# A change to a kernel

A Trainium2 kernel in Tile. Each change is traced through the code before it is run; then its result is given, and at the end why.

## The inputs

From the reference program:

~~~python
D_MODEL = 1024
BATCH = 1
SEQ = 256
DEPTH = 2
CHUNK = 64
Q_BLOCK = 128
EPS = 1e-6
MAX_OFFSET = 4096
HG_HEADS = 4
HG_DK = 128
HG_DV = 128
HG_WIDTH = HG_HEADS * HG_DV
MLA_HEADS = 8
MLA_NOPE = 64
MLA_ROPE = 32
MLA_V = 64
MLA_Q_LORA = 384
MLA_KV_LORA = 256
MLA_DQK = MLA_NOPE + MLA_ROPE
MLA_WIDTH = MLA_HEADS * MLA_V
ROPE_BASE = 10000.0
N_EXPERTS = 16
N_GROUPS = 4
EXPERTS_PER_GROUP = N_EXPERTS // N_GROUPS
TOPK_GROUPS = 1
TOP_K = 2
D_EXPERT = 512
IN_SIZES = (HG_HEADS * HG_DK,
            HG_HEADS * HG_DK,
            HG_HEADS * HG_DV,
            HG_WIDTH,
            MLA_Q_LORA,
            MLA_KV_LORA,
            MLA_ROPE,
            2 * D_MODEL)
IN_COLS = int(sum(IN_SIZES))
IN_SPLITS = tuple(int(v) for v in np.cumsum(IN_SIZES)[:-1])
GRID_W = 64
CTX_LEN = 256
N_MIXERS = 4
BLOCK = 128
WINDOW = 128
WIN_HEADS = 16
WIN_KV = 4
WIN_HD = 64
AX_HEADS = 8
AX_KV = 2
AX_HD = 128
ML_HEADS = 4
ML_DK = 128
ML_DV = 256
ML_CHUNK = 128
D_FF = 2816
def setup_inputs(seed=0):
    out = dict(first_inputs(seed))
    for name, value in second_inputs(seed + 1).items():
        if name != "x":
            out[name + "_2"] = value
    return out
def setup_inputs(seed=0):
    import zlib
    import numpy as np
    out = dict(_drawn_inputs(seed))
    spreads = {}
    factors = {'norm1_g': 3.889,
     'hg_lb_logits': 3.277,
     'hg_norm_g': 3.274,
     'q_norm_g': 3.676,
     'kv_norm_g': 5.863,
     'win_q_norm_2': 8.0,
     'win_k_norm_2': 8.0,
     'win_sink_2': 8.0}
    for name, (base, spread) in spreads.items():
        noise = np.random.default_rng([zlib.crc32(name.encode()), seed]).standard_normal(out[name].shape)
        drawn = base * np.exp(spread * noise) if base else spread * noise
        out[name] = jnp.asarray(drawn.astype(out[name].dtype))
    for name, factor in factors.items():
        out[name] = (out[name] * factor).astype(out[name].dtype)
    return out
~~~

## The kernel

This version passes the check below. Parts that the changes do not touch are left out, as marked.

~~~python
from contextlib import ExitStack, contextmanager, nullcontext
import numpy as np
import concourse.bass as bass
import concourse.tile as tile
from concourse import mybir
from concourse._compat import with_exitstack
F32 = mybir.dt.float32
F32R = mybir.dt.float32r
BF = mybir.dt.bfloat16
I32 = mybir.dt.int32
AF = mybir.ActivationFunctionType
OP = mybir.AluOpType
AX = mybir.AxisListType
PSUM = bass.MemoryType.PSUM
D = 1024
T = 256
KD = D // 128
EPS = 1e-6
NE = 16
SL = 64
FF = 2816
NEG = -1e30
CLAMP = -40.0
HALVES = 23
_CONST_PARTS = {}
PLAN = {"tm0.first": 4}
# ... lines 27 to 34 left out
    def put(name, a):
        a = np.asarray(a, f32).reshape(128, -1)
        if which != (2 if name in ("bd64", "swap", "cosw", "sinw", "band") else 1 if name in ("levels", "scan") else 0):
            return
        at = sum(x.shape[1] for x in parts)
        _CONST_PARTS[name] = (at, a.shape[1])
        parts.append(a)
# ... lines 42 to 53 left out
        same = p[:, None] // m == p[None, :] // m
# ... lines 55 to 70 left out
_TABLES = {n: _tables(i) for i, n in enumerate(("tables", "tables1", "tables2"))}
_ROWS = [
# ... lines 73 to 84 left out
def tile_kernel(ctx, tc, A, out, dbg=None, stop=None):
    nc = tc.nc
    uid = [0]
    def nm(p="t"):
        uid[0] += 1
        return f"{p}_{uid[0]}"
    def pool(name, bufs=1, space=None, es=ctx):
        kw = dict(name=name, bufs=bufs)
        if space is not None:
            kw["space"] = space
        return es.enter_context(tc.tile_pool(reuse_waits="tile", **kw))
    def dump(name, ap):
        if dbg and name in dbg:
            nc.sync.dma_start(dbg[name], ap)
    const = pool("const")
    ring = pool("ring", bufs=6)
    def ctile(shape, dt=F32, name=None):
        n = name or nm("c")
        return const.tile(shape, dt, name=n, tag=n)
    V, S, G, PE = nc.vector, nc.scalar, nc.gpsimd, nc.tensor
    @contextmanager
    def early(n):
        p = tc.cur_priority
        tc.cur_priority = p - n
        yield
        tc.cur_priority = p
    rings = []
    def wtile(kc, n):
        assert kc * n <= 2048
        use = rings.pop(0)
        rings.append(use)
        return use.tile([128, kc, n], F32, name=nm("w"), tag="w")
    def widen(es, n):
        ext = pool(nm("ringx"), n, es=es)
        rings.extend([ext] * n)
        es.callback(lambda: [rings.remove(ext) for _ in range(n)])
    def load_w(src, r0, kc, c0, n, q=None):
        w = wtile(kc, n)
        (q or nc.sync).dma_start(w, src[r0:r0 + kc * 128, c0:c0 + n].rearrange("(k p) n -> p k n", p=128))
        return w
    rings.extend([ring] * 6)
    cst = ctile([128, _TABLES["tables"].shape[1]], name="cst")
    def C(name):
        a, n = _CONST_PARTS[name]
        return cst[:, a:a + n]
# ... lines 130 to 142 left out
        at = 0
# ... lines 144 to 156 left out
    first = [tp.tile([128, 128], F32, name=f"stage{i}") for i in range(2)]
    for i in range(2):
        stage_rows(i, first[i], nc.scalar)
    posi = tp.tile([128, T], I32, name="posi")
# ... lines 161 to 165 left out
    def later_rows():
        nc.sync.dma_start(rbias, A["router_bias"][None, :].to_broadcast([128, NE]))
        nc.sync.dma_start(sink, A["win_sink_2"].to_broadcast([128, 16]))
        for j in range(2):
            nc.sync.dma_start(wrt[:, :, NE * j:NE * j + NE], A["w_router"].rearrange("(k p) e -> p k e", p=128))
        for j, n in enumerate(("win_q_norm_2", "win_k_norm_2")):
            for h in range(2):
                nc.sync.dma_start(wnorm[64 * h:64 * h + 64, j:j + 1], A[n].rearrange("o d -> d o"))
    ident = C("ident")
# ... lines 175 to 183 left out
    def col(name, j=0):
        return colr(name, j, 1)
    def colr(name, j, n):
        return cols[:, stage[name] + j:stage[name] + j + n]
    def conv_col(l, tap, n):
        return col("ffn_conv_2:0", (l * 3 + tap) * 44 + n)
    def sigmoid_(dst, x):
        S.activation(dst, x, AF.Exp, scale=-1.0)
        S.activation(dst, dst, AF.Ln, bias=1.0)
        S.activation(dst, dst, AF.Exp, scale=-1.0)
    flip = [0]
    def evac(dst, src):
        flip[0] ^= 1
        if flip[0]:
            V.tensor_copy(dst, src)
        else:
            S.copy(dst, src)
    def exp_ln_tables():
        tc.keep_in_program_order(S.preload_act_table_set("natural_log_exp_and_others"))
    exp_ln_tables()
    SLOTS = 4
# ... lines 205 to 207 left out
    def put_cols(pp, i, st):
        n, c0 = stage[i]
        ps = pp.tile([128, 512], F32, name=nm("ps"), tag="ps")
        PE.transpose(ps[:, :n], st[:n], ident[:n, :n])
        evac(cols[:, c0:c0 + n], ps[:, :n])
# ... lines 213 to 219 left out
    for b, at, v in ((0, SLOTS - 1, 0), (1, SLOTS - 1, 1), (1, SLOTS + 15, 2)):
        V.tensor_copy(crep[b][:, :, at], cact[:, 8 * v:8 * v + 8])
    for t in range(2):
        for g in range(2):
            ps = par.tile([128, 512], F32, name=nm("ps"), tag="ps")
# ... lines 225 to 231 left out
    with tp_es:
        ang = tp.tile([128, T], F32, name="ang")
        n_ = tp.tile([128, T], F32, name="n_")
        r_ = tp.tile([128, T], F32, name="r_")
# ... lines 236 to 238 left out
        V.tensor_scalar(n_, n_, 12582912.0, None, op0=OP.add)
        V.tensor_scalar(n_, n_, 12582912.0, None, op0=OP.subtract)
# ... lines 241 to 280 left out
    def ada_init(key):
        m = Obj()
        m.t = ctile([128, 2, 48], name=f"mod{key}")
        mods[key] = m
        return m
    def ada_group(key, j0, n, P, sp):
# ... lines 287 to 291 left out
        ps = P.tile([128, 512], F32, name=nm("ps"), tag="ad")
# ... lines 293 to 297 left out
        a = sp.tile([128, 512], F32, name=nm("a"), tag="adas")
        S.copy(a, ps)
        p2 = P.tile([128, 4, 128], F32, name=nm("ps"), tag="ad")
# ... lines 301 to 303 left out
        for v in range(2 if blk else 1):
            r = sp.tile([128, SLOTS, 4], F32, name=nm("ar"), tag="adar")
# ... lines 306 to 308 left out
    def mod(key, part, k, v=0):
        assert (key, 2 * part + k // 4) in done
        return mods[key].t[:, v, 8 * part + k:8 * part + k + 1]
    def gain(key, part, gname, goff, name, v=0):
        assert {(key, 2 * part), (key, 2 * part + 1)} <= done
        t = ctile([128, KD], name=name)
        V.scalar_tensor_tensor(t, mods[key].t[:, v, 8 * part:8 * part + 8], 1.0, colr(gname, goff, KD), op0=OP.add,
                               op1=OP.mult)
        return t
    def rstd_of(sumps, n, dst):
        S.activation(dst, sumps, AF.Ln, scale=1.0 / n, bias=epsc[:dst.shape[0]])
        S.activation(dst, dst, AF.Exp, scale=-0.5)
    def after_square(ins):
        if tables_left[0]:
            tables_left[0] = False
            with tc.issue_after(ins.ins):
                exp_ln_tables()
    def norm_stats(x, pp, sp, also):
        ps = pp.tile([128, 512], F32, name=nm("ps"), tag="ps")
        for k in range(KD):
            sq = sp.tile([128, T], F32, name=nm("sq"), tag="sq")
            after_square(S.activation(sq, x[:, k], AF.Square))
            also(k)
            PE.matmul(ps[:, :T], ones, sq, start=(k == 0), stop=(k == KD - 1))
        r = sp.tile([128, T], F32, name=nm("rs"), tag="rs", bufs=1)
        rstd_of(ps[:, :T], D, r)
        return r
    def split_act(hi, lo, src, lo_eng=None):
        S.copy(hi, src)
        (lo_eng or V).tensor_tensor(lo, src, hi.bitcast(F32), OP.subtract)
    def norm_split(x, gn, sh, pp, sp, w, hh=None, hl=None, before=None, late=None):
# ... lines 340 to 353 left out
        else:
            ps = pp.tile([128, 2, T], F32, name=nm("ps"), tag="ps")
            for k in range(KD):
                sq = sp.tile([128, 2, T], F32, name=nm("sq"), tag="sq")
# ... lines 358 to 362 left out
            r1 = sp.tile([128, T], F32, name=nm("r1"), tag="r1", bufs=1)
            r = sp.tile([128, T], F32, name=nm("rs"), tag="rs", bufs=1)
# ... lines 365 to 379 left out
    def pair(hlp, shape):
        n = int(np.prod(shape))
        assert n <= 1024
        r = []
        for p in ("hi", "lo"):
            t = hlp.tile([128, 1024], F32R, name=nm(p), tag="hl")[:, :n]
            if len(shape) > 1:
                names = "abcd"[:len(shape)]
                t = t.rearrange("p (%s) -> p %s" % (" ".join(names), " ".join(names)), **dict(zip(names, shape)))
            r.append(t)
        return r
    def split_to(hi, lo, raw, lo_eng=None):
        S.copy(hi, raw)
        (lo_eng or V).tensor_tensor(lo, raw, hi.bitcast(F32), OP.subtract)
    def split_w(raw, hlp, kc, widths=(128, 128), engs=(V, G)):
        r, at = [], 0
        for i, n in enumerate(widths):
            hi, lo = pair(hlp, (kc, n))
            split_to(hi, lo, raw[:, :, at:at + n], engs[i])
            r.append((hi, lo))
            at += n
        return r
    def act(hi, lo):
        return (lambda k: hi[:, k]), (lambda k: lo[:, k])
    def mm3(ps, wh, wl, ah, al, start, stop):
        PE.matmul(ps, wh, ah, start=start, stop=False, skip_group_check=True)
        PE.matmul(ps, wh, al, start=False, stop=False, skip_group_check=True)
        PE.matmul(ps, wl, ah, start=False, stop=stop, skip_group_check=True)
    def dense2(pp, ws, a, kc, k0=0, tag="mm"):
        ps = pp.tile([128, 2, T], F32, name=nm("mm"), tag=tag)
        for k in range(kc):
            for b, (wh, wl) in enumerate(ws):
                n = wh.shape[2]
                mm3(ps[:n, b], wh[:, k0 + k], wl[:, k0 + k], a[0](k), a[1](k), k == 0 and b == 0, k == kc - 1)
        return ps
    def dense_tok(pp, ws, hh, hl):
        ps = pp.tile([128, 2, 256], F32, name=nm("mm"), tag="mm")
        for k in range(KD):
            wh, wl = ws[k // 4]
            for t in range(2):
                ts = slice(128 * t, 128 * t + 128)
                mm3(ps[:, t], hh[:, k, ts], hl[:, k, ts], wh[:, k % 4], wl[:, k % 4], k == 0 and t == 0, k == KD - 1)
        return ps
    def weave(steps, fillers):
        fillers = list(fillers)
        for _ in steps:
            if fillers:
                fillers.pop(0)()
        for f in fillers:
            f()
    def token_mix(l):
        key = (0, l)
        with ExitStack() as es:
# ... lines 433 to 437 left out
            class SP:
                def tile(self, shape, dt, name=None, tag=None, bufs=None, bufs_=bufs):
                    tag = {"sq": "t1", "rs": "t1", "adas": "ad", "s2": "t2", "p": "t2", "pT": "t2", "adar": "sm"}.get(tag, tag)
                    return sp_.tile(shape, dt, name=name, tag=tag, bufs=bufs_[tag])
            sp = SP()
            pp = pool("tmp", 1, PSUM, es)
            def H(shape=(128, 2, T), dt=F32):
                return half.tile(list(shape), dt, name=nm("half"), tag="half")
            class PP:
                def tile(self, shape, dt, name=None, tag=None):
                    return pp.tile(shape, dt, name=name, tag=tag, bufs={"ps": 1, "ad": 1, "mm": 3, "lv": 2, "o": 1}[tag])
            P = PP()
            cst1 = hp.tile([128, _TABLES["tables1"].shape[1]], F32, name="cst1")
            def C(name):
                a, n = _CONST_PARTS[name]
                return cst1[:, a:a + n]
            def flat(x):
                return x.rearrange("p a b -> p (a b)")
            def bc2(x):
                return x[:, None, :].to_broadcast([x.shape[0], 2, T])
            def ada(site):
                ada_fill(f"tm{l}.{site}", P, sp)
            hh = hp.tile([128, KD, T], F32R, name="hh")
            hl = hp.tile([128, KD, T], F32R, name="hl")
            w_in = A["w_in"][l]
            pre = []
            def gn1():
                return gain(key, 1, "norm1_g", 8 * l, f"gn1_{l}")
            def first_mods():
                ada("first")
                pre.append(split_w(load_w(w_in, 0, 8, 512, 256), hlp, 8))
                return gn1()
# ... lines 470 to 481 left out
            def proj(c0, s, engs=(V, V)):
                w = pre.pop() if pre else split_w(load_w(w_in, 0, 8, c0 + 256 * s, 256), hlp, 8, engs=engs)
                return dense2(P, w, h, 8)
            R = [Obj() for _ in range(2)]
# ... lines 486 to 527 left out
            def value(s):
                r = R[s]
                raw = load_w(w_in, 0, 8, 1024 + 256 * s, 256)
                ws = []
                for i in range(2):
                    ws.append(pair(hlp, (4, 256)))
                    split_to(*ws[-1], raw[:, 4 * i:4 * i + 4])
                ps = dense_tok(P, ws, hh, hl)
                r.vt = H((128, 2, 256))
                S.copy(r.vt, ps)
                ada(f"i{s}")
            def gate(s):
                r = R[s]
                r.og = H()
                V.tensor_scalar(r.og, proj(1536, s), CLAMP, None, op0=OP.max)
                ada(f"g{s}")
                sg = H()
                sigmoid_(sg, r.og)
                V.tensor_tensor(r.og, r.og, sg, OP.mult)
                for i in range(2):
                    V.tensor_scalar(r.og[:, i], r.og[:, i], col("hg_norm_g", 4 * l + 2 * s + i), None, op0=OP.mult)
            def states(s):
                r = R[s]
                ps = P.tile([128, 2, 2, 128], F32, name=nm("ps"), tag="ps")
# ... lines 552 to 557 left out
                r.st3 = sp.tile([128, 2, 128], F32, name=nm("st3"), tag="st3")
                at_ = [P.tile([128, 4, 128], F32, name=nm("lv"), tag="lv") for _ in range(2)]
# ... lines 560 to 569 left out
            def decays(s):
                r = R[s]
                r.Z = []
                for m in (2, 4, 8, 16, 32, 64):
                    z = sp.tile([128, 2, T], F32, name=nm("z"), tag="z")
# ... lines 575 to 583 left out
            def recur(s):
                r = R[s]
                po = P.tile([128, 2, T], F32, name=nm("o"), tag="o")
                for i in range(2):
                    for t in range(2):
                        ts = slice(128 * t, 128 * t + 128)
                        mk = sp.tile([128, 7, 128], F32, name=nm("mk"), tag="mk")
                        for j0, j1 in ((0, 4), (4, 7)):
                            ps = P.tile([128, 4, 128], F32, name=nm("lv"), tag="lv")
# ... lines 593 to 596 left out
                        at = sp.tile([128, 128], F32, name=nm("at"), tag="at")
# ... lines 598 to 606 left out
                s2 = sp.tile([128, 2, T], F32, name=nm("s2"), tag="s2")
                S.activation(s2, po, AF.Square)
                pn = P.tile([128, 2, T], F32, name=nm("ps"), tag="ps")
# ... lines 610 to 618 left out
            def latent(ps, e, g):
                s_ = sp.tile([128, T], F32, name=nm("sq"), tag="sq")
                S.activation(s_, ps, AF.Square)
                squares.append(s_)
                hi, lo = lat[0][-1][:, e], lat[1][-1][:, e]
                S.activation(hi, ps, AF.Identity, scale=g)
                V.scalar_tensor_tensor(lo, ps, g, hi.bitcast(F32), op0=OP.mult, op1=OP.subtract)
            def latents(s):
                ps = proj(2048, s, (V, V))
                for x in lat:
                    x.append(H(dt=F32R))
                for e in range(2):
                    j = 2 * s + e
                    latent(ps[:, e], e, col("q_norm_g", 3 * l + j) if j < 3 else col("kv_norm_g", 2 * l))
                ada(f"l{s}")
            M = Obj()
            def rope_key():
# ... lines 636 to 643 left out
                kpe = sp.tile([128, T], F32, name=nm("kpe"), tag="kpe")
                t1 = sp.tile([128, 2, T], F32, name=nm("kp1"), tag="s2")
# ... lines 646 to 649 left out
                pq = P.tile([128, 2, T], F32, name=nm("ps"), tag="ps")
                for j in range(5):
                    PE.matmul(pq[:, j // 3], ones, squares[j], start=(j == 0), stop=(j in (2, 4)), skip_group_check=True)
                M.rq = sp.tile([128, 2, T], F32, name=nm("rq"), tag="rq")
                rstd_of(pq[:, 0], 384, M.rq[:, 0])
                rstd_of(pq[:, 1], 256, M.rq[:, 1])
                M.tb = sp.tile([128, T], F32, name=nm("tb"), tag="tb")
# ... lines 657 to 666 left out
            def queries(s):
                hi, lo = pair(hlp, (3, 2, 128))
                for d0, s0, n in ((0, 0, 96), (96, 80, 16), (112, 64, 16)):
                    split_to(hi[:, :, :, d0:d0 + n], lo[:, :, :, d0:d0 + n], M.rqs[s // 2][:, :, 2 * (s % 2):2 * (s % 2) + 2, s0:s0 + n])
                ps = dense2(P, [(hi[:, :, e], lo[:, :, e]) for e in range(2)], ca, 3)
                M.qx[s] = H()
                V.tensor_tensor(M.qx[s], ps, bc2(M.tb), OP.mult)
            def keys_values():
# ... lines 675 to 688 left out
                pr = P.tile([128, 2, 128], F32, name=nm("ps"), tag="ps")
                for t in range(2):
                    PE.transpose(pr[:, t], M.rq[:, 1, 128 * t:128 * t + 128], ident)
                rc = sp.tile([128, 2], F32, name=nm("rc"), tag="sm")
# ... lines 693 to 697 left out
                for t in range(2):
                    ts = slice(128 * t, 128 * t + 128)
                    ps = P.tile([128, 512], F32, name=nm("mm"), tag="mm")
# ... lines 701 to 708 left out
            def attend():
                for hb in range(4):
                    ada(f"a{hb}")
                    po = P.tile([128, 2, T], F32, name=nm("o"), tag="o")
                    pts = []
                    for e in range(2):
                        ps = P.tile([128, 512], F32, name=nm("lv"), tag="lv")
                        sm = sp.tile([128, 8], F32, name=nm("sm"), tag="sm")
                        p_ = sp.tile([128, 384], F32, name=nm("p"), tag="p")
# ... lines 718 to 731 left out
                    for e in range(2):
                        hd = 2 * hb + e
                        pt = P.tile([128, 512], F32, name=nm("ps"), tag="ps")
                        for j in range(3):
                            PE.transpose(pt[:, 128 * j:128 * j + 128], pts[e][:, 128 * j:128 * j + 128], ident)
                        pT = sp.tile([128, 384], F32, name=nm("pT"), tag="pT")
# ... lines 738 to 746 left out
            def branch_gate(n, j):
                ps = proj(2720 + 1024 * j, n, (V, G))
                x_ = sig[n, j] = H()
                V.tensor_scalar(x_, ps, CLAMP, None, op0=OP.max)
                sigmoid_(x_, x_)
            def steps(f, *a):
                return lambda: f(*a)
# ... lines 754 to 798 left out
    def moe(l):
        key = (0, l)
        with ExitStack() as es:
# ... lines 802 to 805 left out
            def ps_(tag="gu", shape=(128, 512)):
                return pp.tile(list(shape), F32, name=nm("ps"), tag=tag, bufs={"gu": 2, "t": 1, "y": 1, "yT": 1}[tag])
            class PP:
                def tile(self, shape, dt, name=None, tag=None):
                    return ps_("gu")
            P = PP()
            hf = mp.tile([128, KD, T], F32, name="hf", tag="b8", bufs=1)
# ... lines 813 to 819 left out
            lgs = sp.tile([128, T], F32, name=nm("lgs"), tag="sq")
# ... lines 821 to 824 left out
            rt = mp.tile([128, 9, 2, NE], F32, name="rt")
# ... lines 826 to 831 left out
            gt = mp.tile([128, 9, 8], F32, name="gt")
# ... lines 833 to 843 left out
            mx = mp.tile([128, 4, 2], F32, name="mx")
            def bc(x, n):
                return x[:, :, None].to_broadcast([128, 2, n])
            def first_max(dst, v, wt, n):
                V.tensor_reduce(mx[:, 0], v, axis=AX.X, op=OP.max)
                V.tensor_tensor(dst, v, bc(mx[:, 0], n), OP.is_equal)
                V.tensor_tensor(dst, dst, wt[:, None, :].to_broadcast([128, 2, n]), OP.mult)
                V.tensor_reduce(mx[:, 1], dst, axis=AX.X, op=OP.max)
                V.tensor_tensor(dst, dst, bc(mx[:, 1], n), OP.is_equal)
# ... lines 853 to 867 left out
            mkb = mp.tile([128, 2, NE], BF, name="mkb")
# ... lines 869 to 873 left out
            PE.matmul(pc[:, 32:48], onesb, mkb[:, 0], start=False, stop=False, skip_group_check=True)
            PE.matmul(pc[:, 32:48], onesb, mkb[:, 1], start=False, stop=True, skip_group_check=True)
            cnt = mp.tile([1, NE], I32, name="cnt")
            V.tensor_copy(cnt, pc[0:1, 32:48])
            V.scalar_tensor_tensor(pos, pc[:, 0:32].rearrange("p (t e) -> p t e", t=2), 1.0, msk, op0=OP.add, op1=OP.mult)
            V.tensor_scalar(pos, pos, -1.0, None, op0=OP.add)
            ht = [mp.tile([128, 2, D], F32R, name=f"ht{i}") for i in range(2)]
            slots = C("slots")
            for t in range(2):
                for g in range(2):
                    ps = ps_("gu")
                    for k in range(4):
                        PE.transpose(ps[:, 128 * k:128 * k + 128], hf[:, 4 * g + k, 128 * t:128 * t + 128], ident)
                    sl = slice(512 * g, 512 * g + 512)
                    split_act(ht[0][:, t, sl], ht[1][:, t, sl], ps)
            tc.keep_in_program_order(S.preload_act_table_set("silu_and_others"))
            def gather(dst, cols_):
                for k0 in range(0, KD, 2):
                    ps = ps_("gu")
                    for k in range(k0, k0 + 2):
                        for t in range(2):
                            for i in range(2):
                                PE.matmul(ps[:, (k - k0) * T:(k - k0) * T + T], ht[i][:, t, 128 * k:128 * k + 128], cols_(t),
                                          start=(k == k0 and t == 0 and i == 0), stop=(t == 1 and i == 1), skip_group_check=True)
                    evac(dst[:, k0:k0 + 2], ps.rearrange("p (k n) -> p k n", n=T))
            def scatter_tab(pg, es_, wc, tabs):
                m = len(es_)
                n = m * SL
                pw = sp.tile([128, 2, 2 * SL], F32, name=nm("pw"), tag="pw", bufs=1)
                ps = ps_("t")
                for t in range(2):
                    V.tensor_tensor(pw[:, t, :n].rearrange("p (e s) -> p e s", e=m), pg(t).bitcast(F32).rearrange("p (e s) -> p e s", e=m),
                                    cmb[:, t, es_[0]:es_[0] + m, None].to_broadcast([128, m, SL]), OP.mult)
                    PE.transpose(ps[:n, 128 * t:128 * t + 128], pw[:, t, :n], ident)
                j = sp.tile([128, T], BF, name=nm("jk"), tag="jk", bufs=1)
                S.activation(j[:n], ps[:n, :T], AF.Copy, accum_out=wc[:n])
                for i, (pt, w) in enumerate(tabs):
                    for r in (0, 64):
                        V.tensor_scalar(pt[r:r + 64], ps[SL * i:SL * i + SL, :T], 0.0, None, op0=OP.is_gt)
                        V.tensor_copy(w[r:r + 64], wc[SL * i:SL * i + SL])
            yT = ps_("yT", (128, KD, T))
            for i in range(4):
                PE.matmul(yT[:, 2 * i:2 * i + 2].rearrange("p a b -> p (a b)"), zerob[:, 0:128], zerob, start=True, stop=False,
                          skip_group_check=True)
            def gate_up(ps, xg, off, wg, wu):
                for k in range(KD):
                    PE.matmul(ps[0:64], xg[:, k, off:off + SL], wg[k // 4][:, k % 4], start=(k == 0), stop=(k == KD - 1), skip_group_check=True)
                    m = PE.matmul(ps[64:128], xg[:, k, off:off + SL], wu[k // 4][:, k % 4], start=(k == 0), stop=(k == KD - 1), skip_group_check=True)
                return m
            def swiglu(ps, tag):
                x_ = sp.tile([128, 512], F32, name=nm("gx"), tag=tag, bufs=1)[64:128]
                S.activation(x_, ps[0:64], AF.Silu)
                V.tensor_tensor(x_, x_, ps[64:128], OP.mult)
                return x_
            def turn(x_, tag, bufs=1):
                pt = ps_("t")
                for j in range(4):
                    PE.transpose(pt[:, SL * j:SL * j + SL], x_[:, 128 * j:128 * j + 128], ident[64:128, 64:128])
                he = sp.tile([128, 4, SL], F32, name=nm("he"), tag=tag, bufs=bufs)
                V.tensor_copy(he, pt[:, :4 * SL].rearrange("p (j s) -> p j s", j=4))
                return he
            def down(he, wd, w, y, tag):
                py = ps_(tag)
                for j in range(4):
                    PE.matmul(py[0:64], he[:, j], wd[j // 2][:, j % 2, 0:512], start=(j == 0), stop=(j == 3), skip_group_check=True)
                    PE.matmul(py[64:128], he[:, j], wd[j // 2][:, j % 2, 512:1024], start=(j == 0), stop=(j == 3), skip_group_check=True)
                for i in range(2):
                    p_ = py[64 * i:64 * i + 64]
                    S.activation(y[0:64, i], p_, AF.Copy, scale=w[64 * i:64 * i + 64])
                    V.scalar_tensor_tensor(y[64:128, i], p_, w[64 * i:64 * i + 64], y[0:64, i].bitcast(F32), op0=OP.mult, op1=OP.subtract)
            def scatter(y, pt):
                for k in range(KD):
                    PE.matmul(yT[:, k], y[:, k // 4, 128 * (k % 4):128 * (k % 4) + 128], pt, start=False, stop=False,
                              skip_group_check=True)
            def beyond(e, w, level):
                with tc.If(counts[e % 4] > SL * level):
                    po = sp.tile([128, 2], F32, name=nm("po"), tag="po", bufs=1)
                    pg = sp.tile([128, 2, 2 * SL], F32R, name=nm("pg"), tag="pgo", bufs=1)
                    for t in range(2):
                        V.tensor_scalar(po[:, t:t + 1], pos[:, t, e:e + 1], float(-SL * level), None, op0=OP.add)
                        for h in range(2):
                            V.tensor_scalar(pg[:, t, SL * h:SL * h + SL], slots, po[:, t:t + 1], None, op0=OP.is_equal)
                    xr = sp.tile([128, 512], F32, name=nm("xr"), tag="gxo", bufs=1)
                    for h in range(2):
                        ps = ps_("gu")
                        for t in range(2):
                            for i in range(2):
                                PE.matmul(ps, pg[:, t], ht[i][:, t, 512 * h:512 * h + 512], start=(t == 0 and i == 0),
                                          stop=(t == 1 and i == 1), skip_group_check=True)
                        (S.copy if h else V.tensor_copy)(xr[64 * h:64 * h + 64], ps[64 * h:64 * h + 64])
                    ps = ps_("t")
                    for j in range(4):
                        PE.transpose(ps[:, 128 * j:128 * j + 128], xr[:, 128 * j:128 * j + 128], ident)
                    xo = sp.tile([128, KD, SL], F32, name=nm("xo"), tag="xo", bufs=1)
                    evac(xo.rearrange("p (h j) s -> p j h s", h=2), ps.rearrange("p (j h s) -> p j h s", j=4, h=2))
                    ptl = sp.tile([128, T], F32R, name=nm("pto"), tag="pto", bufs=1)
                    wc = sp.tile([128, 2], F32, name=nm("wc"), tag="wc", bufs=1)
                    scatter_tab(lambda t: pg[:, t, 0:SL], [e], wc[:, 0:1], [(ptl, wc[:, 1:2])])
                    ps = ps_("gu")
                    gate_up(ps, xo, 0, w[0], w[1])
                    he = turn(swiglu(ps, "gxo"), "heo")
                    y = sp.tile([128, 2, 512], F32R, name=nm("yo"), tag="yo", bufs=1)
                    down(he, w[2], wc[:, 1:2], y, "gu")
                    scatter(y, ptl)
                    if level < 3:
                        beyond(e, w, level + 1)
            order = [(0, 0)] + [x for e in range(1, NE) for x in ((e, 0), (e - 1, 1))] + [(NE - 1, 1)]
            order = [(e, j, i) for e, j in order for i in range(2 if j else 4)]
            wts = {}
            nld = [0]
            def load_ahead(n):
                while n and order:
                    e, j, i = order.pop(0)
                    nld[0] += 1
                    q = nc.scalar if nld[0] > 16 and nld[0] % 2 else None
                    w = load_w(A["w_down"][l, e], 256 * i, 2, 0, 1024, q) if j else load_w(A["w_up" if i % 2 else "w_gate"][l, e], 512 * (i // 2), 4, 0, 512, q)
                    wts.setdefault((e, j), []).append(w)
                    n -= 1
            tabs = {}
            pend, last = None, None
            def finish_down():
                he, wd, tab = pend
                y = sp.tile([128, 2, 512], F32R, name=nm("y"), tag="y", bufs=1)
                down(he, wd, tab[1], y, "y")
                return y, tab[0]
            for e in range(NE):
                g = e // 4
                if e % 4 == 0:
                    _, counts = nc.values_load_multi_w_load_instructions(cnt[0:1, e:e + 4], min_val=0, max_val=T)
                    xg = mp.tile([128, KD, 4 * SL], F32, name=nm("xg"), tag="b8", bufs=1)
                    PG = mp.tile([128, 2, 4 * SL], F32R, name=nm("PG"), tag="PG", bufs=2)
                    for t in range(2):
                        V.tensor_tensor(PG[:, t].rearrange("p (e s) -> p e s", s=SL), slots[:, None, :].to_broadcast([128, 4, SL]),
                                        pos[:, t, e:e + 4, None].to_broadcast([128, 4, SL]), OP.is_equal)
                    gather(xg, lambda t: PG[:, t])
                load_ahead(16 if e == 0 else 6)
                w = (wts[e, 0][0::2], wts[e, 0][1::2], wts[e, 1])
                if e % 2 == 0:
                    wc = sp.tile([128, 1], F32, name=nm("wp"), tag="wp")
                    for i in (e, e + 1):
                        tabs[i] = (mp.tile([128, T], F32R, name=nm("PT"), tag="PT", bufs=4),
                                   sp.tile([128, 1], F32, name=nm("w2"), tag="w2", bufs=4))
                    scatter_tab(lambda t: PG[:, t, SL * (e % 4):SL * (e % 4) + 2 * SL], [e, e + 1], wc, [tabs[e], tabs[e + 1]])
                ps = ps_("gu")
                m = gate_up(ps, xg, SL * (e % 4), w[0], w[1])
                x_ = swiglu(ps, "gx")
                with tc.issue_after(m.ins) if e < NE - 1 else nullcontext():
                    if last:
                        scatter(*last)
                    if pend:
                        last = finish_down()
                pend = (turn(x_, "he", 2), w[2], tabs[e])
                beyond(e, w, 1)
            scatter(*last)
            scatter(*finish_down())
# ... lines 1029 to 1032 left out
    def win_attention(l, key):
        with ExitStack() as es:
# ... lines 1035 to 1037 left out
            cst2 = wp.tile([128, _TABLES["tables2"].shape[1]], F32, name="cst2")
            nc.scalar.dma_start(cst2, A["tables2"])
            def C(name):
                a, n = _CONST_PARTS[name]
                return cst2[:, a:a + n]
            bandb = wp.tile([128, 2, 128], BF, name="bandb")
# ... lines 1044 to 1046 left out
            class PP:
                def tile(self, shape, dt, name=None, tag=None):
                    tag = {"ad": "ps"}.get(tag, tag)
                    return pp.tile(shape, dt, name=name, tag=tag, bufs={"ps": 3, "mm": 4, "o": 1}[tag])
            P = PP()
            hh = hp.tile([128, KD, T], F32R, name="hh2")
            hl = hp.tile([128, KD, T], F32R, name="hl2")
            ch = hp.tile([128, KD, T], F32R, name="ch2")
            cl = hp.tile([128, KD, T], F32R, name="cl2")
            kT = wp.tile([128, 4, 2, T], F32, name="kT")
            gn = gain(key, 1, "norm_mix_2", 8 * l, f"gm_{l}")
            norm_split(xT, gn, lambda k: mod(key, 0, k), P, sp, [kT.rearrange("p a b t -> p (a b) t")[:, k] for k in range(KD)], hh, hl,
                       before=colr("final_g", 0, KD))
            dump("x_first", xT)
            cx = [load_w(A["ctx_2"][0], 128 * t, 1, 0, D)[:, 0] for t in range(2)]
            cT = wp.tile([128, KD, T], F32, name="cT", tag="q8", bufs=1)
            for t in range(2):
                for g in range(2):
                    ps = P.tile([128, 512], F32, name=nm("ps"), tag="ps")
                    for k in range(4):
                        PE.transpose(ps[:, 128 * k:128 * k + 128], cx[t][:, 512 * g + 128 * k:512 * g + 128 * k + 128], ident)
                    evac(cT[:, 4 * g:4 * g + 4, 128 * t:128 * t + 128], ps.rearrange("p (k t) -> p k t", k=4))
            gc = gain(key, 1, "norm_mix_2", 8 * l, "gc", v=1)
            norm_split(cT, gc, lambda k: mod(key, 0, k, 1), P, sp, [cT[:, k] for k in range(KD)], ch, cl)
            h, hc = act(hh, hl), act(ch, cl)
            w_qkv = A["win_w_qkv_2"][0]
            cosw, sinw = C("cosw"), C("sinw")
            def bc2(x):
                return x[:, None, :].to_broadcast([128, 2, T])
            vt = wp.tile([128, 4, T], F32, name="vtw")
            def head_norm(ps, gcol, dst):
                s_ = sp.tile([128, 2, T], F32, name=nm("hs"), tag="hs")
                S.activation(s_, ps, AF.Square)
                pn = P.tile([128, 2, T], F32, name=nm("ps"), tag="ps")
                PE.matmul(pn.rearrange("p a b -> p (a b)"), C("bd64"), s_.rearrange("p a b -> p (a b)"), start=True, stop=True)
                rstd_of(pn, 64, s_)
                V.scalar_tensor_tensor(dst.rearrange("p a b -> p (a b)"), ps.rearrange("p a b -> p (a b)"), gcol,
                                       s_.rearrange("p a b -> p (a b)"), op0=OP.mult, op1=OP.mult)
            def rope(x, dsts):
                ps = P.tile([128, 2, T], F32, name=nm("ps"), tag="ps")
                PE.matmul(ps.rearrange("p a b -> p (a b)"), C("swap"), x.rearrange("p a b -> p (a b)"), start=True, stop=True)
                b_ = sp.tile([128, 2, T], F32, name=nm("rb"), tag="hs")
                V.tensor_tensor(b_, ps, bc2(sinw), OP.mult)
                G.tensor_tensor(x, x, bc2(cosw), OP.mult)
                for d, (p0, p1), j in dsts:
                    if j is None:
                        V.tensor_tensor(d, x, b_, OP.add)
                    else:
                        V.tensor_tensor(d, x[p0:p1, j], b_[p0:p1, j], OP.add)
            wk = split_w(load_w(w_qkv, 0, 8, 1024, 256), hlp, 8)
            wv = split_w(load_w(w_qkv, 0, 8, 1280, 256), hlp, 8)
            for c, a in ((0, h), (1, hc)):
                ps = dense2(P, wk, a, 8)
                x_ = sp.tile([128, 2, T], F32, name=nm("xk"), tag="xk")
# ... lines 1101 to 1110 left out
                x_ = sp.tile([128, 2, T], F32, name=nm("xk"), tag="xk")
                evac(x_, ps)
                pt = P.tile([128, 2, 2, 128], F32, name=nm("ps"), tag="ps")
# ... lines 1114 to 1117 left out
            q = wp.tile([128, KD, T], F32, name="qw", tag="q8", bufs=1)
            for g in range(2):
                for s in range(2):
                    ps = dense2(P, split_w(load_w(w_qkv, 0, 8, 512 * g + 256 * s, 256), hlp, 8), h, 8)
                    x_ = sp.tile([128, 2, T], F32, name=nm("xk"), tag="xk")
# ... lines 1123 to 1129 left out
            nsink = wp.tile([128, 16], F32, name="nsink")
            V.tensor_scalar(nsink, sink, -1.0, None, op0=OP.mult)
            for u in range(16):
# ... lines 1133 to 1135 left out
                sc = [P.tile([128, 512], F32, name=nm("mm"), tag="mm") for _ in range(2)]
                sm = sp.tile([128, 16], F32, name=nm("smw"), tag="smw", bufs=4)
# ... lines 1138 to 1144 left out
                p_ = [sp.tile([128, 512], F32, name=nm("pw"), tag="pw", bufs=4) for _ in range(2)]
# ... lines 1146 to 1152 left out
                for e in range(2):
# ... lines 1154 to 1157 left out
                    pt = P.tile([128, 4, 128], F32, name=nm("ps"), tag="ps")
                    for j in range(4):
                        PE.transpose(pt[:, j], p_[e][:, 128 * j:128 * j + 128], ident)
                    pT.append(sp.tile([128, 4, 128], F32, name=nm("pTw"), tag="pTw", bufs=4))
# ... lines 1162 to 1165 left out
                po = P.tile([128, 512], F32, name=nm("o"), tag="o")
# ... lines 1167 to 1174 left out
    def residual_dense(w_src, a, key, P, hlp):
        a = act(*a)
        for g in range(2):
            for s in range(2):
                ps = dense2(P, split_w(load_w(w_src, 0, 8, 512 * g + 256 * s, 256), hlp, 8), a, 8)
                for e in range(2):
                    n = 4 * g + 2 * s + e
                    V.scalar_tensor_tensor(xT[:, n], ps[:, e], mod(key, 2, n), xT[:, n], op0=OP.mult, op1=OP.add)
    def conv3(dst, y, w):
        S.activation(dst, y, AF.Copy, scale=w(1))
        V.scalar_tensor_tensor(dst[:, 1:T], y[:, 0:T - 1], w(0), dst[:, 1:T], op0=OP.mult, op1=OP.add)
        V.scalar_tensor_tensor(dst[:, 0:T - 1], y[:, 1:T], w(2), dst[:, 0:T - 1], op0=OP.mult, op1=OP.add)
    def short_conv(l, key):
        with ExitStack() as es:
# ... lines 1189 to 1192 left out
            class PP:
                def tile(self, shape, dt, name=None, tag=None):
                    tag = {"ad": "ps"}.get(tag, tag)
                    return pp.tile(shape, dt, name=name, tag=tag, bufs={"ps": 2, "mm": 6}[tag])
            P = PP()
            hh = hp.tile([128, KD, T], F32R, name="hh3")
            hl = hp.tile([128, KD, T], F32R, name="hl3")
            zh = hp.tile([128, KD, T], F32R, name="zh")
            zl = hp.tile([128, KD, T], F32R, name="zl")
            gn = gain(key, 1, "norm_mix_2", 8 * l, f"gm_{l}")
            wt = [sp.tile([128, 2, T], F32, name=nm("wt"), tag=t) for t in ("y", "y", "d", "d")]
            norm_split(xT, gn, lambda k: mod(key, 0, k), P, sp, [wt[k // 2][:, k % 2] for k in range(KD)], hh, hl)
            w_in = A["sc_w_in_2"][0]
            for g in range(2):
                for s in range(2):
                    n = 4 * g + 2 * s
                    pc, pu, pb = [dense2(P, split_w(load_w(w_in, 0, 8, 1024 * j + 128 * n, 256), hlp, 8), act(hh, hl), 8) for j in (1, 2, 0)]
                    y = sp.tile([128, 2, T], F32, name=nm("y"), tag="y")
                    S.copy(y, pc)
                    V.tensor_tensor(y, y, pu, OP.mult)
                    d = sp.tile([128, 2, T], F32, name=nm("d"), tag="d")
# ... lines 1214 to 1219 left out
    def conv_ffn(l, key):
        with ExitStack() as es:
# ... lines 1222 to 1226 left out
            class PP:
                def tile(self, shape, dt, name=None, tag=None):
                    tag = {"ad": "ps"}.get(tag, tag)
                    return pp.tile(shape, dt, name=name, tag=tag, bufs={"ps": 1, "mm": 3, "yT": 1}[tag])
            P = PP()
            hh = hp.tile([128, KD, T], F32R, name="hh4")
            hl = hp.tile([128, KD, T], F32R, name="hl4")
            gn = gain(key, 4, "norm_ffn_2", 8 * l, f"gf_{l}")
            wt = [sp.tile([128, 2, T], F32, name=nm("wt"), tag=t) for t in ("d0", "d0", "d1", "d1")]
            norm_split(xT, gn, lambda k: mod(key, 3, k), P, sp, [wt[k // 2][:, k % 2] for k in range(KD)], hh, hl)
            w_up, w_dn = A["ffn_w_up_2"][l], A["ffn_w_down_2"][l]
            yT = pp.tile([128, KD, T], F32, name=nm("yT"), tag="yT")
            first = [True] * 4
            nb = FF // 128
            def down(g, zh, zl, wd):
                for k in range(2):
                    wdh, wdl = wd[k]
                    last = g + k == nb - 1
                    for n in range(KD):
                        ns = slice(128 * n, 128 * n + 128)
                        mm3(yT[:, n], wdh[:, ns], wdl[:, ns], zh[:, k], zl[:, k], first[n // 2], last)
                        first[n // 2] = False
            pend = None
            for g0 in range(0, nb, 4):
                n4 = min(4, nb - g0)
                for s in range(n4 // 2):
# ... lines 1253 to 1256 left out
                    for j, r in enumerate(rgu):
                        ps = dense2(P, split_w(r, hlp, 8, engs=(V, V)), act(hh, hl), 8)
                        y = sp.tile([128, 2, T], F32, name=nm("y"), tag="y")
                        S.copy(y, ps)
                        d = sp.tile([128, 2, T], F32, name=nm("d"), tag=f"d{j}")
# ... lines 1262 to 1264 left out
                        if j == 0:
                            V.tensor_scalar(d, d, CLAMP, None, op0=OP.max)
                            sg = sp.tile([128, 2, T], F32, name=nm("sg"), tag="sgf")
# ... lines 1268 to 1270 left out
                    zh = sp.tile([128, 2, T], F32R, name=nm("zh"), tag="zh")
                    zl = sp.tile([128, 2, T], F32R, name=nm("zl"), tag="zl")
# ... lines 1273 to 1287 left out
    def ada_fill(site, P, sp):
        n = PLAN.get(site, 0)
        while n and todo:
            key, j = todo.pop(0)
            m = 1
            while m < min(n, SLOTS) and todo and todo[0][0] == key:
                todo.pop(0)
                m += 1
            ada_group(key, j, m, P, sp)
            done.update((key, i) for i in range(j, j + m))
            n -= m
    def finish():
        with ExitStack() as es:
            fp = pool("fin", 1, es=es)
            pp = pool("finp", 2, PSUM, es)
            o = fp.tile([128, 2, D], F32, name="o")
            for t in range(2):
                for g in range(2):
                    ps = pp.tile([128, 512], F32, name=nm("ps"), tag="ps")
                    for k in range(4):
                        PE.transpose(ps[:, 128 * k:128 * k + 128], xT[:, 4 * g + k, 128 * t:128 * t + 128], ident)
                    evac(o[:, t, 512 * g:512 * g + 512], ps)
                nc.sync.dma_start(out[0, 128 * t:128 * t + 128], o[:, t])
# ... lines 1311 to 1330 left out
_INS = ["x", "c", "positions", "ada_w", "ada_b", "norm1_g", "w_in", "hg_lb_logits", "hg_norm_g", "q_norm_g", "w_q_up",
# ... lines 1332 to 1335 left out
def kernel(**inputs):
# ... lines 1337 to 1340 left out
    for name in _INS + list(_TABLES):
        a = _TABLES[name] if name in _TABLES else np.ascontiguousarray(inputs[name])
        arrays[f"in_{name}_dram"] = a
        aps[name] = nc.dram_tensor(f"in_{name}_dram", a.shape, mybir.dt.from_np(a.dtype), kind="ExternalInput").ap()
    o = nc.dram_tensor("out_0_dram", (1, T, D), F32, kind="ExternalOutput").ap()
# ... lines 1346 to 1350 left out
~~~

## The check

Each version is built for the chip and then run in the instruction-level simulator with its race detector on. The run must end, and the outputs must be finite and agree with the reference within bounds. A version can fail by a data race, a semaphore race, a deadlock, NaN or inf, wrong values, a read of memory that it has not written, or a refusal by the build. The simulator fills memory that was never written with NaN and refuses most reads of bytes that still belong to an earlier tile. Tile gives a tile its slot at its first write; tiles of one tag take their slots in the order in which the code first writes them, while other ready work may be reordered; a deadlock over slots is found when the kernel is built.

## Change 1, to the kernel above

~~~diff
--- before.py
+++ after.py
@@ -925,13 +925,11 @@
                 S.activation(x_, ps[0:64], AF.Silu)
                 V.tensor_tensor(x_, x_, ps[64:128], OP.mult)
                 return x_
-            def turn(x_, tag, bufs=1):
+            def turn(x_, he):
                 pt = ps_("t")
                 for j in range(4):
                     PE.transpose(pt[:, SL * j:SL * j + SL], x_[:, 128 * j:128 * j + 128], ident[64:128, 64:128])
-                he = sp.tile([128, 4, SL], F32, name=nm("he"), tag=tag, bufs=bufs)
                 V.tensor_copy(he, pt[:, :4 * SL].rearrange("p (j s) -> p j s", j=4))
-                return he
             def down(he, wd, w, y, tag):
                 py = ps_(tag)
                 for j in range(4):
@@ -946,37 +944,43 @@
                     PE.matmul(yT[:, k], y[:, k // 4, 128 * (k % 4):128 * (k % 4) + 128], pt, start=False, stop=False,
                               skip_group_check=True)
             def beyond(e, w, level):
-                with tc.If(counts[e % 4] > SL * level):
-                    po = sp.tile([128, 2], F32, name=nm("po"), tag="po", bufs=1)
-                    pg = sp.tile([128, 2, 2 * SL], F32R, name=nm("pg"), tag="pgo", bufs=1)
+                po = sp.tile([128, 2], F32, name=nm("po"), tag="po", bufs=1)
+                pg = sp.tile([128, 2, 2 * SL], F32R, name=nm("pg"), tag="pgo", bufs=1)
+                for t in range(2):
+                    V.tensor_scalar(po[:, t:t + 1], pos[:, t, e:e + 1], float(-SL * level), None, op0=OP.add)
+                    for h in range(2):
+                        V.tensor_scalar(pg[:, t, SL * h:SL * h + SL], slots, po[:, t:t + 1], None, op0=OP.is_equal)
+                xr = sp.tile([128, 512], F32, name=nm("xr"), tag="gxo", bufs=1)
+                for h in range(2):
+                    ps = ps_("gu")
                     for t in range(2):
-                        V.tensor_scalar(po[:, t:t + 1], pos[:, t, e:e + 1], float(-SL * level), None, op0=OP.add)
-                        for h in range(2):
-                            V.tensor_scalar(pg[:, t, SL * h:SL * h + SL], slots, po[:, t:t + 1], None, op0=OP.is_equal)
-                    xr = sp.tile([128, 512], F32, name=nm("xr"), tag="gxo", bufs=1)
-                    for h in range(2):
-                        ps = ps_("gu")
-                        for t in range(2):
-                            for i in range(2):
-                                PE.matmul(ps, pg[:, t], ht[i][:, t, 512 * h:512 * h + 512], start=(t == 0 and i == 0),
-                                          stop=(t == 1 and i == 1), skip_group_check=True)
-                        (S.copy if h else V.tensor_copy)(xr[64 * h:64 * h + 64], ps[64 * h:64 * h + 64])
-                    ps = ps_("t")
-                    for j in range(4):
-                        PE.transpose(ps[:, 128 * j:128 * j + 128], xr[:, 128 * j:128 * j + 128], ident)
-                    xo = sp.tile([128, KD, SL], F32, name=nm("xo"), tag="xo", bufs=1)
-                    evac(xo.rearrange("p (h j) s -> p j h s", h=2), ps.rearrange("p (j h s) -> p j h s", j=4, h=2))
-                    ptl = sp.tile([128, T], F32R, name=nm("pto"), tag="pto", bufs=1)
-                    wc = sp.tile([128, 2], F32, name=nm("wc"), tag="wc", bufs=1)
-                    scatter_tab(lambda t: pg[:, t, 0:SL], [e], wc[:, 0:1], [(ptl, wc[:, 1:2])])
-                    ps = ps_("gu")
-                    gate_up(ps, xo, 0, w[0], w[1])
-                    he = turn(swiglu(ps, "gxo"), "heo")
-                    y = sp.tile([128, 2, 512], F32R, name=nm("yo"), tag="yo", bufs=1)
-                    down(he, w[2], wc[:, 1:2], y, "gu")
-                    scatter(y, ptl)
-                    if level < 3:
-                        beyond(e, w, level + 1)
+                        for i in range(2):
+                            PE.matmul(ps, pg[:, t], ht[i][:, t, 512 * h:512 * h + 512], start=(t == 0 and i == 0),
+                                      stop=(t == 1 and i == 1), skip_group_check=True)
+                    (S.copy if h else V.tensor_copy)(xr[64 * h:64 * h + 64], ps[64 * h:64 * h + 64])
+                yield
+                ps = ps_("t")
+                for j in range(4):
+                    PE.transpose(ps[:, 128 * j:128 * j + 128], xr[:, 128 * j:128 * j + 128], ident)
+                xo = sp.tile([128, KD, SL], F32, name=nm("xo"), tag="xo", bufs=1)
+                evac(xo.rearrange("p (h j) s -> p j h s", h=2), ps.rearrange("p (j h s) -> p j h s", j=4, h=2))
+                ptl = sp.tile([128, T], F32R, name=nm("pto"), tag="pto", bufs=1)
+                wc = sp.tile([128, 2], F32, name=nm("wc"), tag="wc", bufs=1)
+                scatter_tab(lambda t: pg[:, t, 0:SL], [e], wc[:, 0:1], [(ptl, wc[:, 1:2])])
+                ps = ps_("gu")
+                gate_up(ps, xo, 0, w[0], w[1])
+                x_ = swiglu(ps, "gxo")
+                yield
+                he = sp.tile([128, 4, SL], F32, name=nm("heo"), tag="heo", bufs=1)
+                turn(x_, he)
+                y = sp.tile([128, 2, 512], F32R, name=nm("yo"), tag="yo", bufs=1)
+                down(he, w[2], wc[:, 1:2], y, "gu")
+                yield
+                scatter(y, ptl)
+                if level < 3:
+                    with tc.If(counts[e % 4] > SL * (level + 1)):
+                        for _ in beyond(e, w, level + 1):
+                            pass
             order = [(0, 0)] + [x for e in range(1, NE) for x in ((e, 0), (e - 1, 1))] + [(NE - 1, 1)]
             order = [(e, j, i) for e, j in order for i in range(2 if j else 4)]
             wts = {}
@@ -990,12 +994,13 @@
                     wts.setdefault((e, j), []).append(w)
                     n -= 1
             tabs = {}
-            pend, last = None, None
-            def finish_down():
-                he, wd, tab = pend
-                y = sp.tile([128, 2, 512], F32R, name=nm("y"), tag="y", bufs=1)
-                down(he, wd, tab[1], y, "y")
-                return y, tab[0]
+            hes, ys = {}, {}
+            def place(i):
+                if i >= 0:
+                    scatter(ys[i], tabs[i][0])
+            def outputs(i):
+                if i >= 0:
+                    down(hes[i], wts[i, 1], tabs[i][1], ys[i], "y")
             for e in range(NE):
                 g = e // 4
                 if e % 4 == 0:
@@ -1014,18 +1019,33 @@
                         tabs[i] = (mp.tile([128, T], F32R, name=nm("PT"), tag="PT", bufs=4),
                                    sp.tile([128, 1], F32, name=nm("w2"), tag="w2", bufs=4))
                     scatter_tab(lambda t: PG[:, t, SL * (e % 4):SL * (e % 4) + 2 * SL], [e, e + 1], wc, [tabs[e], tabs[e + 1]])
-                ps = ps_("gu")
-                m = gate_up(ps, xg, SL * (e % 4), w[0], w[1])
-                x_ = swiglu(ps, "gx")
-                with tc.issue_after(m.ins) if e < NE - 1 else nullcontext():
-                    if last:
-                        scatter(*last)
-                    if pend:
-                        last = finish_down()
-                pend = (turn(x_, "he", 2), w[2], tabs[e])
-                beyond(e, w, 1)
-            scatter(*last)
-            scatter(*finish_down())
+                hes[e] = sp.tile([128, 4, SL], F32, name=nm("he"), tag="he", bufs=2)
+                if e:
+                    ys[e - 1] = sp.tile([128, 2, 512], F32R, name=nm("y"), tag="y", bufs=1)
+                def gated():
+                    ps = ps_("gu")
+                    gate_up(ps, xg, SL * (e % 4), w[0], w[1])
+                    return swiglu(ps, "gx")
+                with tc.If(counts[e % 4] > SL) as longer:
+                    more = beyond(e, w, 1)
+                    next(more)
+                    x_ = gated()
+                    next(more)
+                    place(e - 2)
+                    turn(x_, hes[e])
+                    next(more)
+                    outputs(e - 1)
+                    for _ in more:
+                        pass
+                with longer.Else():
+                    x_ = gated()
+                    place(e - 2)
+                    outputs(e - 1)
+                    turn(x_, hes[e])
+            place(NE - 2)
+            ys[NE - 1] = sp.tile([128, 2, 512], F32R, name=nm("y"), tag="y", bufs=1)
+            outputs(NE - 1)
+            place(NE - 1)
             for k in range(KD):
                 V.scalar_tensor_tensor(xT[:, k], yT[:, k], mod(key, 5, k), xT[:, k], op0=OP.mult, op1=OP.add)
         tables_left[0] = True
~~~

### Trace

1. The hunks in order.
 - `turn(x_, he)`: the caller now supplies `he`. PSUM tag "t" is unchanged.
 - `beyond`: it becomes a generator with three `yield`s. The level-1 `tc.If` moves to the caller and deeper levels keep their own. Tags: "po", "pgo", "gxo", "xo", "pto", "wc", "heo", "yo" (one slot each); PSUM "gu" (2) and "t" (1).
 - `finish_down`, `pend` and `last` become dicts `hes` and `ys`, with helpers `place(i)` (scatter) and `outputs(i)` (down).
 - Loop body: `hes[e]` (tag "he", 2 slots) and `ys[e-1]` (tag "y", 1 slot) are named before an If/Else. Gate/up, scatter, down and turn are all issued inside both branches. `issue_after` is gone.
 - Tail: `place(14)`, a new `ys[15]`, `outputs(15)`, `place(15)`.

2. Generator order. In the If branch the first `next` builds `xr`. Then `gated()` runs. The second `next` runs transposes, `scatter_tab`, `gate_up` and `swiglu`. `place(e-2)`, `turn(x_, hes[e])` and the third `next` (turn, down) follow. Then come `outputs(e-1)` and the final `for`, which runs `scatter(y, ptl)` and the nested levels. There are three `yield`s and three `next`s, so the remaining loop only runs the tail. Nested levels exhaust their generator with `for _ in`. No part is skipped.

3. Does any name bind wrongly? `gated` closes over `e`, `xg`, `w` and is called in the same trip. `outputs(i)` reads `wts[i, 1]`, the list that was formerly `w[2]`. `w[2]` in `beyond` is `wts[e, 1]`. The order list is (0,0)×4, (1,0)×4, (0,1)×2, (2,0)×4, (1,1)×2, which is 16 loads, so `wts[0, 1]` exists at e=0. Each later trip adds up to 6, for instance (3,0) and (2,1) at e=1. The names hold.

4. Which expert is placed and when?
 - e=0: `place(-2)` and `outputs(-1)` do nothing; `turn` fills `hes[0]`.
 - e=1: `outputs(0)` writes `ys[0]`.
 - e=2: `place(0)` reads `ys[0]`, and `outputs(1)` writes `ys[1]`.
 - e=15: `place(13)`, `outputs(14)`.
 - Tail: `place(14)`, `outputs(15)`, `place(15)`.
 Each expert is scattered once, so the arithmetic is intact.

5. Can the PT slots run short? "PT" has four slots, with pairs written at even e. At e=4, experts 4 and 5 need the slots of 0 and 1. `tabs[0]` is last read by `place(0)` in trip 2 and `tabs[1]` by `place(1)` in trip 3. Both are earlier. "w2" is read by `outputs(1)` in trip 2, also earlier.

6. The "he" slots. `hes[e]` is first written by `turn` in the If branch of trip e. With two slots it takes the slot of `hes[e-2]`. `hes[e-2]` is last read by `outputs(e-2)`, which is issued in trip e-1, in both of that trip's branches. Both precede trip e's If. For e=2, `hes[0]` is finished in trip 1. Two slots suffice.

7. The "y" slot: does the same argument hold with `bufs=1`?
 `ys[e-1] = sp.tile([128, 2, 512], F32R, name=nm("y"), tag="y", bufs=1)`.
 At e=1, `ys[0]` is first written inside the If by `outputs(0)` and written again in the Else. No earlier y exists, so it gets the slot.
 At e=2, the If branch issues `place(0)`, reading `ys[0]`, and then `outputs(1)`, the first write of `ys[1]`. That write needs the single slot, which `ys[0]` holds. A slot returns only after all accessors of its tile. `ys[0]` has one more accessor: `place(e - 2)` under `with longer.Else():`, traced after the If body.

8. Could the scheduler bring the Else's `place(0)` forward? An If block is scheduled as a discrete unit whose instructions do not mix with those outside, and the Else must directly follow its If. The If body therefore has to finish scheduling before the Else's scatter can be scheduled. `ys[1]`'s first write waits for the release of `ys[0]`. That release waits for the Else's scatter, and the Else waits for the If body. This is a cycle.

9. Does another reading of slot handling break the cycle? If tiles named outside took slots at the If's entry and gave them back at its exit, `ys[0]` and `ys[1]` would both be needed across the same If/Else in trip 2: two tiles for one slot. That is a cycle too. Only a release computed separately for each branch would escape, and no printed line asks for it. At run time one branch executes and `place` precedes `outputs` in it, so the source reads as safe. The obstacle is the build-time tile lifetime.

10. Why did the code before the change hold? There `scatter(*last)` and `finish_down()` stood outside any If, in order: the last read of the old y, then the first write of the new one. Moving both into two branches adds a later reader of the old tile.

11. Branch-local tags. "gx" with one slot: the If's `x_` is read by the If's `turn`, and the Else makes its own tile after that. "gxo": `xr` is read by four transposes before `swiglu` writes the next "gxo" tile. "gu": `xr`'s two tiles are evacuated before `gated` allocates. `turn` and `scatter_tab` use "t" and evacuate it in sequence. "yo" at level 2 comes after the level-1 `scatter(y, ptl)`. None of these is read from the other branch.

12. PSUM accumulation. `yT` is zeroed by the four `start=True` matmuls on `zerob`, and the scatters all use `start=False`. Reordered scatters only add. In `gate_up`, the two groups lie on partitions 0-63 and 64-127 of one bank, which are different quadrants; the Trainium skill's PSUM page makes the cleared region bank × quadrants, so they stay independent. The values survive.

13. Weight ring. `wts[e-1, 1]` is now last read in trip e's Else instead of before trip e's If. How many slots the ring has after widening is left out, so no count is formed. The tail's `ys[15]` follows `place(14)` outside any branch and is sound.

14. Weighing. The "y" cycle is met at trip e=2, independent of data and engine timing, and a deadlock over slots is found when the kernel is built. No race or wrong value appears before it. The remaining doubt is whether slot release is worked out per branch. The forecast is a deadlock in the build over the single slot of tag "y".

Verdict before the run: it deadlocks (chance of passing: 10 in 100).

### Result

The version deadlocked.

~~~text
DeadlockException: Deadlock detected!
Tile y_710_4263 (needed by I-4391, InstActivation from kernel.py::940) is waiting for a slot of tag 'y' of pool 'moes' (bufs=1); all of that tag's slots are held by y_632_3874.
If the tiles on a line above must be live at the same time, raise bufs= for their tag or give some of them another tag.
  line 1366, in kernel: with tile.TileContext(nc) as tc:
~~~

## Why change 1 failed

Another version passed the same check. Against the failing version:

~~~diff
--- before.py
+++ after.py
@@ -994,13 +994,14 @@
                     wts.setdefault((e, j), []).append(w)
                     n -= 1
             tabs = {}
-            hes, ys = {}, {}
+            hes = [mp.tile([128, 4, SL], F32, name=f"he{i}") for i in range(2)]
+            y_ = mp.tile([128, 2, 512], F32R, name="y_")
             def place(i):
                 if i >= 0:
-                    scatter(ys[i], tabs[i][0])
+                    scatter(y_, tabs[i][0])
             def outputs(i):
                 if i >= 0:
-                    down(hes[i], wts[i, 1], tabs[i][1], ys[i], "y")
+                    down(hes[i % 2], wts[i, 1], tabs[i][1], y_, "y")
             for e in range(NE):
                 g = e // 4
                 if e % 4 == 0:
@@ -1019,9 +1020,6 @@
                         tabs[i] = (mp.tile([128, T], F32R, name=nm("PT"), tag="PT", bufs=4),
                                    sp.tile([128, 1], F32, name=nm("w2"), tag="w2", bufs=4))
                     scatter_tab(lambda t: PG[:, t, SL * (e % 4):SL * (e % 4) + 2 * SL], [e, e + 1], wc, [tabs[e], tabs[e + 1]])
-                hes[e] = sp.tile([128, 4, SL], F32, name=nm("he"), tag="he", bufs=2)
-                if e:
-                    ys[e - 1] = sp.tile([128, 2, 512], F32R, name=nm("y"), tag="y", bufs=1)
                 def gated():
                     ps = ps_("gu")
                     gate_up(ps, xg, SL * (e % 4), w[0], w[1])
@@ -1032,7 +1030,7 @@
                     x_ = gated()
                     next(more)
                     place(e - 2)
-                    turn(x_, hes[e])
+                    turn(x_, hes[e % 2])
                     next(more)
                     outputs(e - 1)
                     for _ in more:
@@ -1041,9 +1039,8 @@
                     x_ = gated()
                     place(e - 2)
                     outputs(e - 1)
-                    turn(x_, hes[e])
+                    turn(x_, hes[e % 2])
             place(NE - 2)
-            ys[NE - 1] = sp.tile([128, 2, 512], F32R, name=nm("y"), tag="y", bufs=1)
             outputs(NE - 1)
             place(NE - 1)
             for k in range(KD):
~~~

The message names one waiting tile and one holder of the single slot of tag 'y' in pool 'moes'. The waiter needs its slot for an `InstActivation`, which fits `S.activation(y[0:64, i], p_, AF.Copy, ...)`, the first write of `y` in `down`.

In the failing version `ys[e - 1]` is a new tile each trip with `bufs=1`, and both branches use the old and the new tile. At e=2 the If body issues `place(0)`, which reads `ys[0]`, then `outputs(1)`, the first write of `ys[1]`. The Else body issues `place(0)` again, so `ys[0]` still has an accessor ahead. A tile's release depends on all its accessors, and an If is scheduled as a unit with its Else directly after it. The first write of `ys[1]` in the If therefore waits for a read that can only follow the If. That the pair is `ys[0]` and `ys[1]` at e=2 is likely; the message gives only tile names.

The repair allocates one `y_` before the loop and uses it in `scatter(y_, tabs[i][0])` and `down(..., y_, "y")`. It also replaces the rotating "he" tiles with two fixed ones, although by step 6 that tag was not at fault. No slot of "y" changes hands, so read-then-rewrite is an ordinary dependency inside each branch. This is a cure: each branch still reads `y_` before overwriting it.

On a chip. The build stops while the instructions are being ordered, so no program exists and nothing reaches a chip.

The trace in hindsight. Steps 7 and 8 decided it: one slot, an If-side first write, and an Else-side reader of the old tile. The message confirms the tag and the `bufs=1`, and its waiting activation fits the first write of the new y in `outputs`. Step 9's doubt, whether release might be worked out per branch, is settled: it was not.

Step 6 holds for "he": `hes[e-2]` is last read in trip e-1's branches, before trip e's If, and the message does not name that tag. Recounted, step 3's first 16 loads and step 5's four "PT" slots agree with the code.

Step 13 rested on the left-out ring widening and claimed no count.

To carry over. When work on rotating tiles moves into both branches of a Tile If/Else, check for each tag whether the If body first writes a tile whose slot is held by one the Else still reads; with one slot that deadlocks the build, and a single tile allocated before the loop avoids it.
